# A change to a kernel

A Trainium2 kernel in Tile for eight cores. Each change is traced through the code before it is run; then its result is given, and at the end why.

## The inputs

From the reference program:

~~~python
D_MODEL = 1024
BATCH = 1
SEQ = 256
DEPTH = 1
POOL_WINDOWS = (2, 4, 8, 16)
POOL_GROUPS = 4
POOL_GC = 64
POOL_W = POOL_GROUPS * POOL_GC
M_HEADS = 4
M_DH = 64
M_W = M_HEADS * M_DH
M_CONV = 4
M_CHUNK = 128
A_HEADS = 8
A_DH = 64
A_W = A_HEADS * A_DH
MOBA_BLOCK = 256
MOBA_TOPK = 3
Q_BLOCK = 128
MIX_W = POOL_W + M_W + A_W
OFF_MQK = POOL_W
OFF_MV = OFF_MQK + 2 * M_W
OFF_MO = OFF_MV + M_W
OFF_MI = OFF_MO + M_W
OFF_MF = OFF_MI + M_HEADS
OFF_A = OFF_MF + M_HEADS
IN_W = OFF_A + 3 * A_W
D_FF = 2816
FFN_CONV = 3
EPS = 1e-6
kernel_name = 'hybrid_pool_mlstm_moba_convffn'
_drawn_inputs = setup_float32
def setup_float32(seed: int = 0) -> dict:
    key = jax.random.key(0)
    ks = jax.random.split(key, 18)
    nrm = jax.random.normal
    f32 = jnp.float32
    return {
        'x': nrm(ks[0], (BATCH, SEQ, D_MODEL), f32),
        'ln1_g': 1.0 + 0.02 * nrm(ks[1], (DEPTH, D_MODEL), f32),
        'w_in': nrm(ks[2], (DEPTH, D_MODEL, IN_W), f32) * D_MODEL ** -0.5,
        'pool_w': nrm(ks[3], (DEPTH, POOL_GROUPS, POOL_GC, POOL_GC), f32) * POOL_GC ** -0.5,
        'pool_scale': 1.0 + 0.1 * nrm(ks[4], (DEPTH, POOL_W), f32),
        'm_conv': nrm(ks[5], (DEPTH, M_CONV, 2 * M_W), f32) * M_CONV ** -0.5,
        'm_b_i': 0.1 * nrm(ks[6], (DEPTH, M_HEADS), f32),
        'm_b_f': jnp.linspace(3.0, 6.0, M_HEADS, dtype=f32)[None, :] + 0.01 * nrm(ks[7], (DEPTH, M_HEADS), f32),
        'm_norm_g': 1.0 + 0.02 * nrm(ks[8], (DEPTH, M_W), f32),
        'a_q_g': 1.0 + 0.02 * nrm(ks[9], (DEPTH, A_DH), f32),
        'a_k_g': 1.0 + 0.02 * nrm(ks[10], (DEPTH, A_DH), f32),
        'w_out': nrm(ks[11], (DEPTH, MIX_W, D_MODEL), f32) * MIX_W ** -0.5,
        'ln2_g': 1.0 + 0.02 * nrm(ks[12], (DEPTH, D_MODEL), f32),
        'w_up': nrm(ks[13], (DEPTH, D_MODEL, 2 * D_FF), f32) * D_MODEL ** -0.5,
        'ffn_conv': nrm(ks[14], (DEPTH, FFN_CONV, 2 * D_FF), f32) * FFN_CONV ** -0.5,
        'w_down': nrm(ks[15], (DEPTH, D_FF, D_MODEL), f32) * D_FF ** -0.5,
    }
def setup_float32(seed=0):
    import zlib
    import numpy as np
    out = dict(_drawn_inputs(seed))
    spreads = {}
    factors = {'ln1_g': 3.854,
     'm_b_i': 195.212,
     'm_norm_g': 29.081,
     'a_q_g': 8.0,
     'a_k_g': 8.0,
     'ln2_g': 4.284}
    for name, (base, spread) in spreads.items():
        noise = np.random.default_rng([zlib.crc32(name.encode()), seed]).standard_normal(out[name].shape)
        drawn = base * np.exp(spread * noise) if base else spread * noise
        out[name] = __import__('jax').numpy.asarray(drawn.astype(out[name].dtype))
    for name, factor in factors.items():
        out[name] = (out[name] * factor).astype(out[name].dtype)
    return out
def setup_inputs():
    return {k: jnp.asarray(v).astype(jnp.bfloat16) for k, v in setup_float32(0).items()}
~~~

## The kernel

This version passes the check below.

~~~python
import numpy as np
import ml_dtypes
import concourse.bass as bass
from concourse import mybir
dt = mybir.dt
F32, BF, F32R = dt.float32, dt.bfloat16, dt.float32r
AF = mybir.ActivationFunctionType
OP = mybir.AluOpType
AX = mybir.AxisListType
ALL = ("core_a", "core_b", "hbm")
EPS = 1e-6
NEG = -1e30
WARM1, WARM2, WARM3 = 4, 2, 4
GROUPS = [list(range(8))]
def input_shard_spec():
    return {"w_out": (None, None, ALL), "w_down": (None, ALL, None)}
def _consts():
    i = np.arange(128)
    upper = (i[:, None] <= i[None, :]).astype(np.float32)
    mask_e = np.where(i[:, None] <= i[None, :], 0.0, NEG)
    mask_l = np.where(i[None, :] <= i[:, None], 0.0, NEG)
    return np.concatenate([-upper, -mask_e, mask_l], axis=1).astype(ml_dtypes.bfloat16)
def _pool_mats():
    out = np.zeros((4, 128, 384), np.float32)
    for g, w in enumerate((2, 4, 8, 16)):
        a = np.zeros((256, 256), np.float32)
        for t in range(256):
            lo = max(t + 1 - w, 0)
            a[t, lo:t + 1] = 1.0 / (t + 1 - lo)
            a[t, t] -= 1.0
        out[g, :, 0:256] = a[:, 0:128].T
        out[g, :, 256:384] = a[128:256, 128:256].T
    return out.reshape(512, 384).astype(ml_dtypes.bfloat16)
def kernel(tc, ins, outs):
    nc = tc.nc
    with tc.sbuf_pool(name="sb", bufs=1) as sb, tc.psum_pool(name="ps", bufs=1) as ps:
        with tc.manual_schedule():
            _emit(nc, tc, sb, ps, ins, outs[0])
def _emit(nc, tc, sb, ps, ins, out):
    x, w_in, w_up = ins["x"][0], ins["w_in"][0], ins["w_up"][0]
    cb_dram = nc.inline_tensor(_consts(), name="cb_const")
    pm_dram = nc.inline_tensor(_pool_mats(), name="pm_const")
    V, A, T, G = nc.vector, nc.scalar, nc.tensor, nc.gpsimd
    def S(shape, dtype, name):
        return sb.tile(shape, dtype, name=name)
    def P(shape, dtype, name, bank):
        return ps.tile(shape, dtype, name=name, tag="b%d" % bank)
    mix_all = [S([128, 8, 128], BF, "mix_all%d" % t) for t in range(2)]
    x1_all = [S([128, 8, 128], BF, "x1_all%d" % t) for t in range(2)]
    ssq_all = [S([128, 8, 1], F32, "ssq_all%d" % t) for t in range(2)]
    a2a_in = [S([128, 8, 128], BF, "a2a_in%d" % t) for t in range(2)]
    fin = [S([128, 8, 128], BF, "fin%d" % t) for t in range(2)]
    a2h = [S([128, 8, 64], BF, "a2h%d" % h) for h in range(2)]
    ones_b = S([128, 128], BF, "ones_b")
    idt = S([128, 128], BF, "idt")
    V.memset(idt[:], 1.0)
    V.memset(ones_b[:], 1.0)
    xs = S([128, 2, 1024], BF, "xs")
    cb = S([128, 384], BF, "cb")
    rowa = S([8, 128], BF, "rowa")
    rowb = S([6, 128], BF, "rowb")
    rowc = S([3, 128], BF, "rowc")
    frow = S([64, 352], BF, "frow")
    wg = S([128, 8, 8], BF, "wg")
    wqk = S([128, 8, 128], BF, "wqk")
    wm = S([128, 8, 128], BF, "wm")
    wv = S([128, 8, 224], BF, "wv")
    b8 = S([128, 8], BF, "b8")
    pw = S([128, 128], BF, "pw")
    pm = S([128, 384], BF, "pm")
    xo = S([128, 2, 128], BF, "xo")
    V.memset(rowb[:], 0.0)
    V.memset(pw[:], 0.0)
    V.memset(rowc[:], 0.0)
    nc.sync.dma_start(out=xs[:, 0], in_=x[0:128, :])
    nc.sync.dma_start(out=rowa[:], in_=ins["ln1_g"][0].rearrange("(k p) -> k p", p=128))
    nc.sync.dma_start(out=xs[:, 1], in_=x[128:256, :])
    A.preload_act_table_set("natural_log_exp_and_others")
    ap = A.partition_id()
    ah = ap // 2
    A.dma_start(out=wm[:, :, 0:64], in_=w_in[:, bass.ds(ah * 64 + 256, 64)].rearrange("(k p) d -> p k d", p=128))
    A.dma_start(out=wm[:, :, 64:128], in_=w_in[:, bass.ds(ah * 64 + 512, 64)].rearrange("(k p) d -> p k d", p=128))
    nc.sync.dma_start(out=wg[:], in_=w_in[:, 1280:1288].rearrange("(k p) d -> p k d", p=128))
    sp = nc.sync.partition_id()
    sh = sp // 2
    def wload(dst, off, n):
        nc.sync.dma_start(out=dst, in_=w_in[:, bass.ds(off, n)].rearrange("(k p) d -> p k d", p=128))
    nc.sync.dma_start(out=rowb[0:4, :].rearrange("j (a d) -> j a d", a=2),
                      in_=ins["m_conv"][0].rearrange("j (a d) -> j a d", a=2)[:, :, bass.ds(sh * 64, 64)])
    wload(wqk[:, :, 0:64], sp * 64 + 1288, 64)
    wload(wqk[:, :, 64:128], sp * 64 + 1800, 64)
    wload(wv[:, :, 64:128], sh * 64 + 768, 64)
    wload(wv[:, :, 0:64], sp * 64 + 2312, 64)
    wload(wv[:, :, 128:160], sp * 32 + 1024, 32)
    wload(wv[:, :, 160:224], sh * 64, 64)
    G.affine_select(out=idt[:], in_=idt[:], pattern=[[1, 128]], compare_op=OP.is_equal, fill=0.0, base=0, channel_multiplier=-1)
    G.dma_start(out=rowb[4:5, 0:64], in_=ins["a_q_g"][:, :])
    G.dma_start(out=rowb[5:6, 0:64], in_=ins["a_k_g"][:, :])
    G.dma_start(out=cb[:], in_=cb_dram[:])
    G.dma_start(out=b8[:, 0:4], in_=ins["m_b_i"][:, :].to_broadcast([128, 4]))
    G.dma_start(out=b8[:, 4:8], in_=ins["m_b_f"][:, :].to_broadcast([128, 4]))
    G.memset(frow[:], 0.0)
    gp = G.partition_id()
    gh = gp // 2
    fc = ins["ffn_conv"][0]
    G.dma_start(out=frow[0:3, :], in_=fc[:, bass.ds(gp * 352, 352)])
    G.dma_start(out=frow[32:35, :], in_=fc[:, bass.ds(gp * 352 + 2816, 352)])
    G.dma_start(out=rowc[0:1, 0:32], in_=ins["pool_scale"][:, bass.ds(gp * 32, 32)])
    G.dma_start(out=rowc[1:2, 0:32], in_=ins["m_norm_g"][:, bass.ds(gp * 32, 32)])
    G.dma_start(out=rowc[2:3, :], in_=ins["ln2_g"][:, bass.ds(gp * 128, 128)])
    G.dma_start(out=pm[:], in_=pm_dram[bass.ds(gh * 128, 128), :])
    G.dma_start(out=pw[0:64, 64:96], in_=ins["pool_w"][0].rearrange("g c d -> (g c) d")[bass.ds(gh * 64, 64), bass.ds((gp % 2) * 32, 32)])
    wo = S([128, 8, 128], BF, "wo")
    wod = ins["w_out"][0]
    nc.sync.dma_start(out=wo[0:64], in_=wod[512:1024].rearrange("(r p) d -> p r d", p=64))
    nc.sync.dma_start(out=wo[64:96], in_=wod[0:256].rearrange("(r p) d -> p r d", p=32))
    nc.sync.dma_start(out=wo[96:128], in_=wod[256:512].rearrange("(r p) d -> p r d", p=32))
    wu = S([128, 8, 2, 352], BF, "wu")
    for a in range(2):
        nc.sync.dma_start(out=wu[:, :, a, :], in_=w_up[:, bass.ds(sp * 352 + 2816 * a, 352)].rearrange("(k p) d -> p k d", p=128))
    wd = S([128, 3, 1024], BF, "wd")
    nones = S([128, 128], F32, "nones")
    zpad = S([128, 259], BF, "zpad")
    vz = S([128, 2, 384], BF, "vz")
    hm = S([128, 2, 128], BF, "hm")
    blk = S([128, 128], BF, "blk")
    psc = S([128, 1], F32, "psc")
    zer = S([128, 128], F32, "zer")
    epsc = S([128, 1], F32, "epsc")
    us = S([128, 3, 2, 258], BF, "us")
    V.memset(nones[:], -1.0)
    V.memset(zpad[:, 0:3], 0.0)
    V.memset(vz[:, :, 64:128], 0.0)
    V.memset(vz[:, :, 192:193], 1.0)
    V.memset(vz[:, :, 320:384], 0.0)
    V.memset(hm[:], 0.0)
    V.memset(blk[:], 0.0)
    V.memset(blk[0:64, 0:64], 1.0)
    V.memset(blk[64:128, 64:128], 1.0)
    V.memset(psc[0:64], 1.0)
    V.memset(zer[:], 0.0)
    V.memset(us[:, :, :, 0:2], 0.0)
    V.memset(epsc[:], EPS)
    lneps = S([128, 1], F32, "lneps")
    V.memset(lneps[:], float(np.log(64 * EPS)))
    I_b, mE, mL = idt[:], cb[:, 128:256], cb[:, 256:384]
    cf = S([128, 256], F32, "cf")
    I_f, nU_f = cf[:, 0:128], cf[:, 128:256]
    Ir = S([128, 128], F32R, "Ir")
    V.tensor_copy(cf[:, 0:128], I_b)
    V.tensor_copy(Ir[:], I_b)
    vp = V.partition_id()
    vh = vp // 2
    vo = (vp % 2) * 32
    dmy = P([128, 512], F32, "dmy", 7)
    def dummy(n, w=512):
        for _ in range(n):
            T.matmul(dmy[:, 0:w], ones_b[:], ones_b[:, 0:1].to_broadcast([128, w]), start=True, stop=True)
    def rsqrt(dst, src, scale=1.0, bias=0.0):
        A.activation(dst, src, AF.Ln, scale=scale, bias=bias)
        A.activation(dst, dst, AF.Exp, scale=-0.5)
    cc_cm = tc.collective(replica_groups=GROUPS, shared_outs=[b[:] for b in mix_all + x1_all + ssq_all + a2a_in[0:1] + a2h + fin], sems=12)
    cc = cc_cm.__enter__()
    s_mix, s_x1, s_a2a, s_fin, s_ssq, s_h = [cc.sems[2 * i:2 * i + 2] for i in range(6)]
    dummy(5)
    ssx = S([128, 2], F32, "ssx")
    junk = S([128, 1024], BF, "junk")
    junk2 = S([128, 2], F32, "junk2")
    junkv = S([128, 512], BF, "junkv")
    ssx0 = S([128, 2], F32, "ssx0")
    pxD = [[P([128, 4, 128], BF, "pxT%d0" % t, (0, 2)[t]), P([128, 3 - t, 128], BF, "pxT%d1" % t, (1, 6)[t])] for t in range(2)]
    pxA = [P([128, 1 + t, 128], BF, "pxA%d" % t, (4, 3)[t]) for t in range(2)]
    xT = S([128, 2, 8, 128], BF, "xT")
    cola = S([128, 8], F32, "cola")
    colb = S([128, 6], F32, "colb")
    colc = S([128, 3], F32, "colc")
    fcol = S([128, 3, 64], F32, "fcol")
    ptra = P([128, 8], BF, "ptra", 5)
    V.scalar_tensor_tensor(junkv[:], xs[:, 0, 0:512], 1.0, xs[:, 0, 0:512], OP.mult, OP.mult, accum_out=ssx0[:, 0:1])
    for t in range(2):
        for k in range(8):
            n = 7 - t
            dst = pxA[t][:, k - n] if k >= n else pxD[t][k // 4][:, k % 4]
            T.transpose(dst, xs[:, t, k * 128:k * 128 + 128], I_b)
            if t == 0 and k == 3:
                T.transpose(ptra[:], rowa[:], I_b[0:8, 0:8])
                V.tensor_copy(cola[:], ptra[:])
        if t == 0:
            A.activation(junk[:, 0:512], xs[:, 0, 512:1024], AF.Square, accum_out=ssx0[:, 1:2])
        else:
            A.activation(junk[:], xs[:, t], AF.Square, accum_out=ssx[:, t:t + 1])
        for h in range(2):
            n = (4, 3 - t)[h]
            V.tensor_tensor(xT[:, t, 4 * h:4 * h + n], pxD[t][h][:],
                            cola[:, 4 * h:4 * h + n].unsqueeze(2).to_broadcast([128, n, 128]), OP.mult)
        if t == 0:
            V.tensor_tensor(ssx[:, 0:1], ssx0[:, 0:1], ssx0[:, 1:2], OP.add)
    for t in range(2):
        for k in range(7 - t, 8):
            A.activation(xT[:, t, k], pxA[t][:, k - 7 + t], AF.Copy, scale=cola[:, k:k + 1])
    r = S([128, 2], F32R, "r")
    A.activation(junk2[:], ssx[:], AF.Ln, scale=1.0 / 1024, bias=epsc[:])
    A.activation(r[:], junk2[:], AF.Exp, scale=-0.5)
    pg = P([128, 2, 8], F32, "pg", 3)
    for t in range(2):
        for k in range(8):
            T.matmul(pg[:, t], xT[:, t, k], wg[:, k], start=k == 0, stop=k == 7)
        if t == 0:
            ptrb = P([128, 6], BF, "ptrb", 5)
            T.transpose(ptrb[:], rowb[:], I_b[0:6, 0:6])
    V.tensor_copy(colb[:], ptrb[:])
    diag = S([128, 4, 128], BF, "diag")
    V.tensor_scalar(diag[:, 0], I_b, colb[:, 0:1], None, OP.mult)
    prbc = P([128, 256], F32, "prbc", 6)
    for t in range(2):
        T.matmul(prbc[:, t * 128:t * 128 + 128], r[:, t:t + 1].to_broadcast([128, 128]), Ir[:], start=True, stop=True)
    rbc = S([128, 256], F32, "rbc")
    A.copy(rbc[:], prbc[:])
    A.copy(xo[:], xs[:, :, bass.ds(ap * 128, 128)])
    gz = S([128, 2, 2], F32, "gz")
    V.tensor_tensor(gz[:].unsqueeze(3), pg[:].rearrange("p t (a h) -> p t a h", a=2)[:, :, :, bass.ds(vh, 1)],
                    r[:].bitcast(F32).unsqueeze(2).unsqueeze(3).to_broadcast([128, 2, 2, 1]), OP.mult)
    V.tensor_tensor(gz[:].unsqueeze(3), gz[:].unsqueeze(3),
                    b8[:].rearrange("p (a h) -> p a h", a=2)[:, :, bass.ds(vh, 1)].unsqueeze(1).to_broadcast([128, 2, 2, 1]), OP.add)
    gi, gf = gz[:, :, 0], gz[:, :, 1]
    for j in range(1, 2):
        V.tensor_scalar(diag[:, j], I_b, colb[:, j:j + 1], None, OP.mult)
    gqk = S([64, 1], F32, "gqk")
    V.tensor_scalar(gqk[:], colb[0:64, 4:5], colb[0:64, 5:6], 0.125, OP.mult, OP.mult)
    tl = S([128, 2], F32, "tl")
    V.scalar_tensor_tensor(tl[:], gf, -1.0, gf, OP.mult, OP.min)
    for j in range(2, 4):
        V.tensor_scalar(diag[:, j], I_b, colb[:, j:j + 1], None, OP.mult)
    A.activation(tl[:], tl[:], AF.Exp)
    A.activation(tl[:], tl[:], AF.Ln, bias=1.0)
    pzT = P([128, 256], F32, "pzT", 0)
    for k in range(8):
        T.matmul(pzT[:], wm[:, k], xT[:, :, k], start=k == 0, stop=k == 7)
    V.tensor_copy(cf[:, 128:256], cb[:, 0:128])
    lf = S([128, 2], F32, "lf")
    V.scalar_tensor_tensor(lf[:], gf, 0.0, tl[:], OP.min, OP.subtract)
    V.tensor_tensor(zpad[:, 3:259], pzT[:], rbc[:], OP.mult)
    rf = r[:].bitcast(F32)
    eps64 = S([128, 2], BF, "eps64")
    negr = S([128, 2], F32, "negr")
    V.tensor_scalar(eps64[:], ssx[:], EPS / 16, 64 * EPS * EPS, OP.mult, OP.add)
    V.tensor_scalar(negr[:], rf, -1.0, None, OP.mult)
    pqk = P([128, 256], F32, "pqk", 2)
    for k in range(8):
        T.matmul(pqk[:], wqk[:, k], xT[:, :, k], start=k == 0, stop=k == 7)
    pgc = P([128, 2], F32, "pgc", 3)
    T.matmul(pgc[:], nU_f, lf[:], start=True, stop=False, skip_group_check=True)
    T.matmul(pgc[:, 1:2], nones[:], lf[:, 0:1], start=False, stop=True, skip_group_check=True)
    pc = P([128, 256], F32, "pc", 6)
    for j in range(4):
        T.matmul(pc[:], diag[:, j], zpad[:, j:j + 256], start=j == 0, stop=j == 3)
    sqk = S([128, 256], BF, "sqk")
    A.activation(sqk[:], pqk[:], AF.Square)
    ng = S([128, 2], F32, "ng")
    acol = S([128, 2], F32, "acol")
    V.tensor_tensor(acol[:], gi, pgc[:], OP.add)
    V.tensor_copy(ng[:], pgc[:])
    ec = S([128, 256], F32, "ec")
    A.activation(ec[:], pc[:], AF.Exp, scale=-1.0)
    A.activation(ec[:], ec[:], AF.Ln, bias=1.0)
    pab = [P([128, 128], F32, "pab%d" % t, (5, 0)[t]) for t in range(2)]
    for t in range(2):
        T.matmul(pab[t][:], acol[:, t:t + 1].to_broadcast([128, 128]), I_f, start=True, stop=True)
    M = S([128, 256], F32, "M")
    V.tensor_tensor_scan(M[:, 0:128], zer[:], pab[0][:], 0.0, OP.max, OP.max)
    V.tensor_tensor_scan(M[:, 128:256], zer[:], pab[1][:], M[:, 127:128], OP.max, OP.max)
    E = S([128, 3, 128], F32, "E")
    G.tensor_scalar(E[:, 1], M[:, 128:256], acol[:, 0:1], 0.0, OP.subtract, OP.max)
    V.scalar_tensor_tensor(E[:, 2], M[:, 128:256], acol[:, 1:2], mE, OP.subtract, OP.max)
    V.scalar_tensor_tensor(E[:, 0], M[:, 0:128], acol[:, 0:1], mE, OP.subtract, OP.max)
    fd = S([128, 18, 128], BF, "fd")
    def taps(eng, aj, ms):
        for m in ms:
            mc = 96 if m == 2 else 128
            for a, j in aj:
                eng.tensor_scalar(fd[0:mc, a * 9 + j * 3 + m, 0:mc], I_b[0:mc, 0:mc], fcol[0:mc, m, 32 * a + j:32 * a + j + 1], None, OP.mult)
    AJ = [(a, j) for a in range(2) for j in range(3)]
    pz = P([128, 2, 160], F32, "pz", 4)
    pz2c = P([128, 132], F32, "pz2", 7)
    pz2, ptrc = pz2c[:, 0:128].rearrange("p (t f) -> p t f", t=2), pz2c[:, 128:131]
    def proj(dst, lo, hi, ts):
        for t in ts:
            for k in range(8):
                T.matmul(dst[:, t], xT[:, t, k], wv[:, k, lo:hi], start=k == 0, stop=k == 7)
    psk = P([128, 256], F32, "psk", 1)
    for t in range(2):
        T.matmul(psk[:, t * 128:t * 128 + 128], eps64[:, t:t + 1].to_broadcast([128, 128]), I_b, start=t == 0, stop=False, skip_group_check=True)
    T.matmul(psk[:], blk[:], sqk[:], start=False, stop=True, skip_group_check=True)
    proj(pz, 0, 160, [0])
    pfr = P([128, 3, 64], BF, "pfr", 5)
    for m in range(3):
        mc = 96 if m == 2 else 128
        T.transpose(pfr[0:mc, m], frow[:, m * 128:m * 128 + mc], I_b[0:64, 0:64])
    proj(pz, 0, 160, [1])
    rk = S([128, 256], F32, "rk")
    A.activation(ec[:], ec[:], AF.Exp, scale=-1.0)
    rsqrt(rk[:], psk[:], 1.0 / 64)
    A.copy(fcol[:, 0:2], pfr[:, 0:2])
    A.copy(fcol[0:96, 2], pfr[0:96, 2])
    mq = S([64, 256], BF, "mq")
    mk = S([64, 256], BF, "mk")
    V.tensor_tensor(mq[:], pc[0:64], ec[0:64], OP.mult)
    V.scalar_tensor_tensor(mk[:], pc[64:128], 0.125, ec[64:128], OP.mult, OP.mult)
    qT = S([64, 256], F32R, "qT")
    kT = S([64, 256], F32R, "kT")
    V.tensor_tensor(kT[:], pqk[64:128], rk[64:128], OP.mult)
    V.scalar_tensor_tensor(qT[:], pqk[0:64], gqk[:], rk[0:64], OP.mult, OP.mult)
    va = vz[:, :, 0:128]
    A.activation(E[:], E[:], AF.Exp, scale=-1.0)
    eo = S([128, 2, 32], F32, "eo")
    eD = S([128, 2], F32, "eD")
    for t in range(2):
        A.activation(vz[:, t, 0:256].rearrange("p (w d) -> p w d", w=2)[:, :, 0:64], pz[:, t, 0:128].rearrange("p (w d) -> p w d", w=2),
                     AF.Copy, scale=rf[:, t:t + 1])
    for t in range(2):
        A.activation(eo[:, t], pz[:, t, 128:160], AF.Exp, scale=negr[:, t:t + 1])
    A.activation(eo[:], eo[:], AF.Ln, bias=1.0)
    A.activation(eo[:], eo[:], AF.Exp, scale=-1.0)
    taps(G, AJ[0:3], [0])
    pmc = P([128, 2], F32, "pmc", 3)
    for t in range(2):
        T.matmul(pmc[:, t:t + 1], M[0:1, t * 128:t * 128 + 128], nones[0:1, 0:1], start=True, stop=True)
    pqkm = P([128, 3, 128], F32, "pqkm", 0)
    T.matmul(pqkm[:, 0:2].rearrange("p a b -> p (a b)"), mk[:, 0:128], mq[:], start=True, stop=True)
    T.matmul(pqkm[:, 2], mk[:, 128:256], mq[:, 128:256], start=True, stop=True)
    pS = [P([128, 256], F32, "pS0", 6), P([128, 256], F32, "pS1", 1)]
    for t in range(2):
        n = 128 * (t + 1)
        T.matmul(pS[t][:, n - 128:n], I_b, mL, start=True, stop=False, skip_group_check=True)
        T.matmul(pS[t][:, 0:n], qT[:, t * 128:t * 128 + 128], kT[:, 0:n], start=False, stop=True, skip_group_check=True)
    nmax = S([128, 2], F32, "nmax")
    nmt = S([128, 2], F32, "nmt")
    W = S([128, 3, 128], BF, "W")
    V.tensor_tensor(nmt[:], pmc[:], ng[:], OP.add)
    V.tensor_tensor(W[:], pqkm[:], E[:], OP.mult)
    V.tensor_scalar(nmt[:], nmt[:], 40.0, -34.0, OP.min, OP.max)
    V.tensor_reduce(nmax[:, 0:1], pS[0][:, 0:128], AX.X, OP.max, negate=True)
    V.tensor_reduce(nmax[:, 1:2], pS[1][:], AX.X, OP.max, negate=True)
    pn = P([128, 2, 65], F32, "pn", 3)
    T.matmul(pn[:, 0], W[:, 0], vz[:, 0, 128:193], start=True, stop=True)
    T.matmul(pn[:, 1], W[:, 1], vz[:, 0, 128:193], start=True, stop=False)
    T.matmul(pn[:, 1], W[:, 2], vz[:, 1, 128:193], start=False, stop=True)
    T.matmul(ptrc, rowc[:], I_b[0:3, 0:3], start=True, stop=True, skip_group_check=True)
    proj(pz2, 160, 224, [0, 1])
    sqn = S([128, 2, 65], F32, "sqn")
    rsum = S([128, 2], F32, "rsum")
    Pm = S([128, 2, 256], BF, "Pm")
    rinv = S([128, 2], F32, "rinv")
    dg = S([128, 2, 128], BF, "dg")
    nsq = S([128, 2], F32, "nsq")
    hr = S([128, 2], F32, "hr")
    dT = S([128, 256], BF, "dT")
    PT = S([128, 3, 128], BF, "PT")
    mixT = [S([128, 128], BF, "mixT%d" % t) for t in range(2)]
    A.activation(eD[:], nmt[:], AF.Exp, scale=2.0, bias=lneps[:])
    A.activation(Pm[:, 0, 0:128], pS[0][:, 0:128], AF.Exp, bias=nmax[:, 0:1], accum_out=rsum[:, 0:1])
    A.activation(sqn[:], pn[:], AF.Square)
    A.activation(Pm[:, 1], pS[1][:], AF.Exp, bias=nmax[:, 1:2], accum_out=rsum[:, 1:2])
    dmy = P([128, 512], F32, "dmy1", 4)
    dummy(1)
    pPT = [P([128, 128], F32, "pPT0", 2), P([128, 2, 128], F32, "pPT1", 6)]
    V.reciprocal(rinv[:, 0:1], rsum[:, 0:1])
    V.tensor_scalar(dg[:, 0], I_b, rinv[:, 0:1], None, OP.mult)
    T.matmul(pPT[0][:], Pm[:, 0, 0:128], dg[:, 0], start=True, stop=True)
    dummy(1)
    V.tensor_reduce(nsq[:], sqn[:, :, 0:64], AX.X, OP.add)
    for t in range(2):
        A.activation(vz[:, t, 256:320], pz2[:, t], AF.Copy, scale=rf[:, t:t + 1])
    pd = P([128, 256], F32, "pd", 0)
    T.matmul(pd[:], vz[:, 0, 256:384], pm[:, 0:256], start=True, stop=False)
    T.matmul(pd[:, 128:256], vz[:, 1, 256:384], pm[:, 256:384], start=False, stop=True)
    V.scalar_tensor_tensor(hr[:], sqn[:, :, 64], 64 * EPS, eD[:], OP.mult, OP.max)
    V.reciprocal(rinv[:, 1:2], rsum[:, 1:2])
    V.tensor_tensor(hr[:], hr[:], nsq[:], OP.add)
    V.tensor_scalar(dg[:, 1], I_b, rinv[:, 1:2], None, OP.mult)
    T.matmul(pPT[1][:, 0], Pm[:, 1, 0:128], dg[:, 1], start=True, stop=True)
    T.matmul(pPT[1][:, 1], Pm[:, 1, 128:256], dg[:, 1], start=True, stop=True)
    A.activation(hr[:], hr[:], AF.Ln, scale=1.0 / 64)
    A.copy(PT[:, 0], pPT[0][:])
    A.activation(hr[:], hr[:], AF.Exp, scale=-0.5)
    V.tensor_copy(psc[64:96], ptrc[0:32, 0:1])
    V.tensor_copy(psc[96:128], ptrc[0:32, 1:2])
    V.tensor_copy(colc[:, 2:3], ptrc[:, 2:3])
    pmx = [P([128, 128], F32, "pmx%d" % t, (5, 1)[t]) for t in range(2)]
    T.matmul(pmx[0][:], va[:, 0], PT[:, 0], start=True, stop=False)
    A.copy(dT[:], pd[:])
    A.copy(PT[:, 1:3], pPT[1][:])
    for t in range(2):
        V.scalar_tensor_tensor(hm[:, t, 96:128], pn[:, t, bass.ds(vo, 32)], hr[:, t:t + 1], eo[:, t], OP.mult, OP.mult)
    T.matmul(pmx[0][:], pw[:], dT[:, 0:128], start=False, stop=False)
    T.matmul(pmx[0][:], hm[:, 0], I_b, start=False, stop=True)
    T.matmul(pmx[1][:], pw[:], dT[:, 128:256], start=True, stop=False)
    T.matmul(pmx[1][:], va[:, 0], PT[:, 1], start=False, stop=False)
    T.matmul(pmx[1][:], va[:, 1], PT[:, 2], start=False, stop=False)
    T.matmul(pmx[1][:], hm[:, 1], I_b, start=False, stop=True)
    V.tensor_scalar(mixT[0][:], pmx[0][:], psc[:], None, OP.mult)
    A.activation(mixT[1][:], pmx[1][:], AF.Copy, scale=psc[:])
    HT = range(2)
    for t in HT:
        cc.remote_dma_broadcast_einops(mix_all[t][:], mixT[t][:], remote_sem=s_mix[t], repeat="R p f -> S p R f")
    V.memset(wd[0:1, 0, 0:1], 0.0)
    wdd = ins["w_down"][0]
    nc.sync.dma_start(out=wd[:, 0], in_=wdd[0:128])
    taps(V, AJ[0:3], [1])
    taps(V, AJ, [2])
    px1 = [P([128, 128], F32, "px1_%d" % t, 5 + t) for t in HT]
    for t in HT:
        T.matmul(px1[t][:], xo[:, t], I_b, start=True, stop=False, skip_group_check=True)
    dmy = P([128, 512], F32, "dmy3", 4)
    dummy(WARM1)
    x1g = [S([128, 128], BF, "x1g%d" % t) for t in HT]
    x1q = [S([128, 128], BF, "x1q%d" % t) for t in HT]
    x1f = S([128, 2, 128], F32R, "x1f")
    pss = P([128, 2], F32, "pss", 3)
    pf = P([128, 2, 128], F32, "pf", 7)
    ssq = [S([128, 1], F32, "ssq%d" % t) for t in HT]
    for t in HT:
        cc.wait_inc(s_mix[t], 16, acquire=[mix_all[t][:]])
        for k in range(8):
            T.matmul(px1[t][:], wo[:, k], mix_all[t][:, k], start=False, stop=k == 7, skip_group_check=True)
        V.tensor_scalar(x1g[t][:], px1[t][:], colc[:, 2:3], None, OP.mult)
        cc.remote_dma_broadcast_einops(x1_all[t][:], x1g[t][:], remote_sem=s_x1[t], repeat="R p f -> S p R f")
        A.activation(x1q[t][:], px1[t][:], AF.Square)
        A.copy(x1f[:, t], px1[t][:])
    dummy(WARM2)
    for t in HT:
        T.matmul(pss[:, t:t + 1], x1q[t][:], ones_b[:, 0:1], start=True, stop=True)
        V.tensor_copy(ssq[t][:], pss[:, t:t + 1])
        cc.remote_dma_broadcast_einops(ssq_all[t][:], ssq[t][:], remote_sem=s_ssq[t], repeat="R p f -> S p R f")
        T.matmul(pf[:, t, 0:128 - 64 * t], x1f[:, t], Ir[:, 0:128 - 64 * t], start=t == 0, stop=False, skip_group_check=True)
        dummy(1, 256 * (2 - t))
    act = S([128, 3, 256], BF, "act")
    sg = S([128, 3, 128], F32, "sg")
    dn = [S([128, 8, 128], BF, "dn%d" % t) for t in HT]
    res = [S([128, 128], BF, "res%d" % t) for t in HT]
    r2 = [S([128, 1], F32R, "r2_%d" % t) for t in HT]
    q2 = [S([128, 1], F32, "q2_%d" % t) for t in HT]
    r2bc = [S([128, 128], F32, "r2bc%d" % t) for t in HT]
    V.memset(wd[0:1, 1:3, 0:1], 0.0)
    nc.sync.dma_start(out=wd[:, 1], in_=wdd[128:256])
    nc.sync.dma_start(out=wd[0:96, 2], in_=wdd[256:352])
    pu, pcv, pdn = {}, {}, {}
    u1 = S([128, 3, 128], F32, "u1")
    def mcs(m):
        return 96 if m == 2 else 128
    def norm(t):
        V.tensor_reduce(q2[t][:], ssq_all[t][:].rearrange("p r t -> p t r"), AX.X, OP.add)
        A.activation(q2[t][:], q2[t][:], AF.Ln, scale=1.0 / 1024, bias=epsc[:])
        A.activation(r2[t][:], q2[t][:], AF.Exp, scale=-0.5)
    def bcast(t):
        pr2 = P([128, 128], F32, "pr2_%d" % t, 3 + t)
        T.matmul(pr2[:], r2[t][:].to_broadcast([128, 128]), Ir[:], start=True, stop=True)
        V.tensor_copy(r2bc[t][:], pr2[:])
    def up(t, m, aa=(0, 1)):
        if 0 in aa:
            pu[t, m] = P([128, 2, 128], F32, "pu%d%d" % (t, m), m)
        for a in aa:
            for k in range(8):
                T.matmul(pu[t, m][0:mcs(m), a], wu[:, k, a, m * 128:m * 128 + mcs(m)], x1_all[t][:, k], start=k == 0, stop=k == 7)
    def scale(t, m):
        mc = mcs(m)
        for aa in ((slice(0, 1), slice(1, 2)) if (t, m) == (1, 2) else (slice(0, 2),)):
            n = aa.stop - aa.start
            V.tensor_tensor(us[0:mc, m, aa, 2 + 128 * t:130 + 128 * t], pu[t, m][0:mc, aa],
                            r2bc[t][0:mc].unsqueeze(1).to_broadcast([mc, n, 128]), OP.mult)
    on_pe = ((0, 2), (1, 2))
    def conv(t, m):
        mc = mcs(m)
        for a in range(1 + ((t, m) in on_pe)):
            pcv[t, m, a] = P([128, 128], F32, "pcv%d%d%d" % (t, m, a), 3 + (m + a) % 2)
            for j in range(3):
                T.matmul(pcv[t, m, a][0:mc], fd[0:mc, a * 9 + j * 3 + m, 0:mc], us[0:mc, m, a, 128 * t + j:128 * t + j + 128], start=j == 0, stop=j == 2)
        A.activation(sg[0:mc, m], pcv[t, m, 0][0:mc], AF.Silu)
    def tap(t, m):
        mc = mcs(m)
        if (t, m) not in on_pe:
            A.activation(u1[0:mc, m], us[0:mc, m, 1, 128 * t:128 * t + 128], AF.Copy, scale=fcol[0:mc, m, 32:33])
            for j in (1, 2):
                V.scalar_tensor_tensor(u1[0:mc, m], us[0:mc, m, 1, 128 * t + j:128 * t + j + 128], fcol[0:mc, m, 32 + j:33 + j], u1[0:mc, m], OP.mult, OP.add)
    def gate(t, m):
        mc = mcs(m)
        V.tensor_tensor(act[0:mc, m, t * 128:t * 128 + 128], sg[0:mc, m], pcv[t, m, 1][0:mc] if (t, m) in on_pe else u1[0:mc, m], OP.mult)
    dn1 = S([128, 2, 8, 64], BF, "dn1h")
    def down(t, m, nn=None):
        mc = mcs(m)
        for n in nn or range(2 + 2 * t):
            if m == 0:
                pdn[t, n] = P([128, 512 // (1 + t)], F32, "pdn%d%d" % (t, n), ((5, 6), (0, 1, 5, 6))[t][n])
            if t == 0:
                rhs = wd[0:mc, m, n * 512:n * 512 + 512]
            else:
                rhs = wd[0:mc, m].rearrange("p (c h j) -> p h c j", c=8, h=2)[:, n // 2, 4 * (n % 2):4 * (n % 2) + 4]
            T.matmul(pdn[t, n][:], act[0:mc, m, t * 128:t * 128 + 128], rhs, start=m == 0, stop=m == 2)
    def scatter0():
        for n in range(2):
            A.copy(dn[0][:, 4 * n:4 * n + 4], pdn[0, n][:].rearrange("p (c f) -> p c f", c=4))
        cc.remote_dma_broadcast_einops(a2a_in[0][:], dn[0][:], remote_sem=s_a2a[0], rearrange="R p S f -> S p R f")
    def scatter1():
        for h in range(2):
            for n in range(2):
                dst, src = dn1[:, h, 4 * n:4 * n + 4], pdn[1, 2 * h + n][:].rearrange("p (c f) -> p c f", c=4)
                if n == 0:
                    V.tensor_copy(dst, src)
                else:
                    A.copy(dst, src)
            cc.remote_dma_broadcast_einops(a2h[h][:], dn1[:, h], remote_sem=s_a2a[1] if h == 0 else s_h[0], rearrange="R p S f -> S p R f")
    def total0():
        cc.wait_inc(s_a2a[0], 16, acquire=[a2a_in[0][:]])
        for k in range(8):
            T.matmul(pf[:, 0], I_b, a2a_in[0][:, k], start=False, stop=k == 7, skip_group_check=True)
        V.tensor_copy(res[0][:], pf[:, 0])
        cc.remote_dma_broadcast_einops(fin[0][:], res[0][:], remote_sem=s_fin[0], repeat="R p f -> S p R f")
    res1 = [S([128, 64], BF, "res1%d" % h) for h in range(2)]
    def total1():
        pfh = [pf[:, 1, 0:64], pfb[:]]
        for h in range(2):
            cc.wait_inc(s_a2a[1] if h == 0 else s_h[0], 16, acquire=[a2h[h][:]])
            for k in range(8):
                T.matmul(pfh[h], I_b, a2h[h][:, k], start=False, stop=k == 7, skip_group_check=True)
            V.tensor_copy(res1[h][:], pfh[h])
            cc.remote_dma_broadcast_einops(fin[1][:, :, 64 * h:64 * h + 64], res1[h][:], remote_sem=s_fin[1] if h == 0 else s_h[1], repeat="R p f -> S p R f")
    def store(t):
        if t == 0:
            cc.wait_inc(s_fin[0], 16, acquire=[fin[0][:]])
        else:
            for h in range(2):
                cc.wait_inc(s_fin[1] if h == 0 else s_h[1], 16, acquire=[fin[1][:, :, 64 * h:64 * h + 64]])
        nc.sync.dma_start(out=out[0, t * 128:t * 128 + 128, :], in_=fin[t][:].rearrange("p r f -> p (r f)"))
    cc.wait_inc(s_x1[0], 16, acquire=[x1_all[0][:]])
    up(0, 0)
    for t in HT:
        cc.wait_inc(s_ssq[t], 16, acquire=[ssq_all[t][:]])
        norm(t)
    up(0, 1, (0,))
    bcast(0)
    up(0, 1, (1,))
    cc.wait_inc(s_x1[1], 16, acquire=[x1_all[1][:]])
    A.preload_act_table_set("silu_and_others")
    scale(0, 0)
    bcast(1)
    up(0, 2)
    scale(0, 1)
    tap(0, 0)
    conv(0, 0)
    scale(0, 2)
    up(1, 0)
    gate(0, 0)
    tap(0, 1)
    conv(0, 1)
    scale(1, 0)
    gate(0, 1)
    conv(0, 2)
    up(1, 1)
    gate(0, 2)
    down(0, 0)
    down(0, 1)
    tap(1, 0)
    scale(1, 1)
    tap(1, 1)
    conv(1, 0)
    gate(1, 0)
    down(0, 2)
    up(1, 2)
    scatter0()
    conv(1, 1)
    scale(1, 2)
    gate(1, 1)
    down(1, 0, (0, 1, 2))
    conv(1, 2)
    down(1, 0, (3,))
    down(1, 1)
    gate(1, 2)
    down(1, 2)
    scatter1()
    total0()
    store(0)
    dmy = P([128, 512], F32, "dmy2", 2)
    pfb = P([128, 64], F32, "pfb", 3)
    T.matmul(pfb[:], x1f[:, 1], Ir[:, 64:128], start=True, stop=False, skip_group_check=True)
    dummy(WARM3)
    total1()
    store(1)
    cc_cm.__exit__(None, None, None)
~~~

## The check

Each version is built for the chip and then run in the instruction-level simulator with its race detector on. The run must end, and the outputs must be finite and agree with the reference within bounds. A version can fail by a data race, a semaphore race, a deadlock, NaN or inf, wrong values, a read of memory that it has not written, or a refusal by the build. The simulator fills memory that was never written with NaN and refuses most reads of bytes that still belong to an earlier tile. Tile gives a tile its slot at its first write; tiles of one tag take their slots in the order in which the code first writes them, while other ready work may be reordered; a deadlock over slots is found when the kernel is built.

## Change 1, to the kernel above

~~~diff
--- before.py
+++ after.py
@@ -270,9 +270,9 @@
     V.tensor_tensor_scan(M[:, 0:128], zer[:], pab[0][:], 0.0, OP.max, OP.max)
     V.tensor_tensor_scan(M[:, 128:256], zer[:], pab[1][:], M[:, 127:128], OP.max, OP.max)
     E = S([128, 3, 128], F32, "E")
-    G.tensor_scalar(E[:, 1], M[:, 128:256], acol[:, 0:1], 0.0, OP.subtract, OP.max)
-    V.scalar_tensor_tensor(E[:, 2], M[:, 128:256], acol[:, 1:2], mE, OP.subtract, OP.max)
-    V.scalar_tensor_tensor(E[:, 0], M[:, 0:128], acol[:, 0:1], mE, OP.subtract, OP.max)
+    Em = S([128, 2, 128], F32, "Em")
+    G.tensor_tensor(Em[:, 1], M[:, 128:256], mE, OP.max)
+    V.tensor_tensor(Em[:, 0], M[:, 0:128], mE, OP.max)
     fd = S([128, 18, 128], BF, "fd")
     def taps(eng, aj, ms):
         for m in ms:
@@ -292,16 +292,13 @@
         T.matmul(psk[:, t * 128:t * 128 + 128], eps64[:, t:t + 1].to_broadcast([128, 128]), I_b, start=t == 0, stop=False, skip_group_check=True)
     T.matmul(psk[:], blk[:], sqk[:], start=False, stop=True, skip_group_check=True)
     proj(pz, 0, 160, [0])
-    pfr = P([128, 3, 64], BF, "pfr", 5)
-    for m in range(3):
-        mc = 96 if m == 2 else 128
-        T.transpose(pfr[0:mc, m], frow[:, m * 128:m * 128 + mc], I_b[0:64, 0:64])
     proj(pz, 0, 160, [1])
     rk = S([128, 256], F32, "rk")
     A.activation(ec[:], ec[:], AF.Exp, scale=-1.0)
     rsqrt(rk[:], psk[:], 1.0 / 64)
-    A.copy(fcol[:, 0:2], pfr[:, 0:2])
-    A.copy(fcol[0:96, 2], pfr[0:96, 2])
+    A.activation(E[:, 0], Em[:, 0], AF.Exp, scale=-1.0, bias=acol[:, 0:1])
+    A.activation(E[:, 1], M[:, 128:256], AF.Exp, scale=-1.0, bias=acol[:, 0:1])
+    A.activation(E[:, 2], Em[:, 1], AF.Exp, scale=-1.0, bias=acol[:, 1:2])
     mq = S([64, 256], BF, "mq")
     mk = S([64, 256], BF, "mk")
     V.tensor_tensor(mq[:], pc[0:64], ec[0:64], OP.mult)
@@ -311,7 +308,6 @@
     V.tensor_tensor(kT[:], pqk[64:128], rk[64:128], OP.mult)
     V.scalar_tensor_tensor(qT[:], pqk[0:64], gqk[:], rk[0:64], OP.mult, OP.mult)
     va = vz[:, :, 0:128]
-    A.activation(E[:], E[:], AF.Exp, scale=-1.0)
     eo = S([128, 2, 32], F32, "eo")
     eD = S([128, 2], F32, "eD")
     for t in range(2):
@@ -319,34 +315,37 @@
                      AF.Copy, scale=rf[:, t:t + 1])
     for t in range(2):
         A.activation(eo[:, t], pz[:, t, 128:160], AF.Exp, scale=negr[:, t:t + 1])
-    A.activation(eo[:], eo[:], AF.Ln, bias=1.0)
-    A.activation(eo[:], eo[:], AF.Exp, scale=-1.0)
-    taps(G, AJ[0:3], [0])
     pmc = P([128, 2], F32, "pmc", 3)
     for t in range(2):
         T.matmul(pmc[:, t:t + 1], M[0:1, t * 128:t * 128 + 128], nones[0:1, 0:1], start=True, stop=True)
     pqkm = P([128, 3, 128], F32, "pqkm", 0)
     T.matmul(pqkm[:, 0:2].rearrange("p a b -> p (a b)"), mk[:, 0:128], mq[:], start=True, stop=True)
     T.matmul(pqkm[:, 2], mk[:, 128:256], mq[:, 128:256], start=True, stop=True)
+    T.matmul(ptrc, rowc[:], I_b[0:3, 0:3], start=True, stop=True, skip_group_check=True)
+    proj(pz2, 160, 224, [0])
     pS = [P([128, 256], F32, "pS0", 6), P([128, 256], F32, "pS1", 1)]
-    for t in range(2):
+    def score(t):
         n = 128 * (t + 1)
         T.matmul(pS[t][:, n - 128:n], I_b, mL, start=True, stop=False, skip_group_check=True)
         T.matmul(pS[t][:, 0:n], qT[:, t * 128:t * 128 + 128], kT[:, 0:n], start=False, stop=True, skip_group_check=True)
+    score(0)
+    proj(pz2, 160, 224, [1])
     nmax = S([128, 2], F32, "nmax")
     nmt = S([128, 2], F32, "nmt")
     W = S([128, 3, 128], BF, "W")
+    V.tensor_tensor(W[:], pqkm[:], E[:], OP.mult)
     V.tensor_tensor(nmt[:], pmc[:], ng[:], OP.add)
-    V.tensor_tensor(W[:], pqkm[:], E[:], OP.mult)
+    V.tensor_reduce(nmax[:, 0:1], pS[0][:, 0:128], AX.X, OP.max, negate=True)
     V.tensor_scalar(nmt[:], nmt[:], 40.0, -34.0, OP.min, OP.max)
-    V.tensor_reduce(nmax[:, 0:1], pS[0][:, 0:128], AX.X, OP.max, negate=True)
-    V.tensor_reduce(nmax[:, 1:2], pS[1][:], AX.X, OP.max, negate=True)
+    V.tensor_tensor(vz[:, :, 256:320], pz2, rf.unsqueeze(2).to_broadcast([128, 2, 64]), OP.mult)
     pn = P([128, 2, 65], F32, "pn", 3)
     T.matmul(pn[:, 0], W[:, 0], vz[:, 0, 128:193], start=True, stop=True)
     T.matmul(pn[:, 1], W[:, 1], vz[:, 0, 128:193], start=True, stop=False)
     T.matmul(pn[:, 1], W[:, 2], vz[:, 1, 128:193], start=False, stop=True)
-    T.matmul(ptrc, rowc[:], I_b[0:3, 0:3], start=True, stop=True, skip_group_check=True)
-    proj(pz2, 160, 224, [0, 1])
+    score(1)
+    pd = P([128, 256], F32, "pd", 0)
+    T.matmul(pd[:], vz[:, 0, 256:384], pm[:, 0:256], start=True, stop=False)
+    T.matmul(pd[:, 128:256], vz[:, 1, 256:384], pm[:, 256:384], start=False, stop=True)
     sqn = S([128, 2, 65], F32, "sqn")
     rsum = S([128, 2], F32, "rsum")
     Pm = S([128, 2, 256], BF, "Pm")
@@ -357,39 +356,43 @@
     dT = S([128, 256], BF, "dT")
     PT = S([128, 3, 128], BF, "PT")
     mixT = [S([128, 128], BF, "mixT%d" % t) for t in range(2)]
+    A.activation(sqn[:], pn[:], AF.Square)
+    A.activation(Pm[:, 0, 0:128], pS[0][:, 0:128], AF.Exp, bias=nmax[:, 0:1], accum_out=rsum[:, 0:1])
+    A.activation(eo[:], eo[:], AF.Ln, bias=1.0)
     A.activation(eD[:], nmt[:], AF.Exp, scale=2.0, bias=lneps[:])
-    A.activation(Pm[:, 0, 0:128], pS[0][:, 0:128], AF.Exp, bias=nmax[:, 0:1], accum_out=rsum[:, 0:1])
-    A.activation(sqn[:], pn[:], AF.Square)
+    V.tensor_reduce(nsq[:], sqn[:, :, 0:64], AX.X, OP.add)
+    V.tensor_reduce(nmax[:, 1:2], pS[1][:], AX.X, OP.max, negate=True)
     A.activation(Pm[:, 1], pS[1][:], AF.Exp, bias=nmax[:, 1:2], accum_out=rsum[:, 1:2])
+    V.reciprocal(rinv[:, 0:1], rsum[:, 0:1])
     dmy = P([128, 512], F32, "dmy1", 4)
     dummy(1)
+    V.scalar_tensor_tensor(hr[:], sqn[:, :, 64], 64 * EPS, eD[:], OP.mult, OP.max)
+    V.tensor_scalar(dg[:, 0], I_b, rinv[:, 0:1], None, OP.mult)
+    V.tensor_tensor(hr[:], hr[:], nsq[:], OP.add)
     pPT = [P([128, 128], F32, "pPT0", 2), P([128, 2, 128], F32, "pPT1", 6)]
-    V.reciprocal(rinv[:, 0:1], rsum[:, 0:1])
-    V.tensor_scalar(dg[:, 0], I_b, rinv[:, 0:1], None, OP.mult)
     T.matmul(pPT[0][:], Pm[:, 0, 0:128], dg[:, 0], start=True, stop=True)
     dummy(1)
-    V.tensor_reduce(nsq[:], sqn[:, :, 0:64], AX.X, OP.add)
-    for t in range(2):
-        A.activation(vz[:, t, 256:320], pz2[:, t], AF.Copy, scale=rf[:, t:t + 1])
-    pd = P([128, 256], F32, "pd", 0)
-    T.matmul(pd[:], vz[:, 0, 256:384], pm[:, 0:256], start=True, stop=False)
-    T.matmul(pd[:, 128:256], vz[:, 1, 256:384], pm[:, 256:384], start=False, stop=True)
-    V.scalar_tensor_tensor(hr[:], sqn[:, :, 64], 64 * EPS, eD[:], OP.mult, OP.max)
-    V.reciprocal(rinv[:, 1:2], rsum[:, 1:2])
-    V.tensor_tensor(hr[:], hr[:], nsq[:], OP.add)
-    V.tensor_scalar(dg[:, 1], I_b, rinv[:, 1:2], None, OP.mult)
-    T.matmul(pPT[1][:, 0], Pm[:, 1, 0:128], dg[:, 1], start=True, stop=True)
-    T.matmul(pPT[1][:, 1], Pm[:, 1, 128:256], dg[:, 1], start=True, stop=True)
     A.activation(hr[:], hr[:], AF.Ln, scale=1.0 / 64)
-    A.copy(PT[:, 0], pPT[0][:])
+    A.activation(eo[:], eo[:], AF.Exp, scale=-1.0)
     A.activation(hr[:], hr[:], AF.Exp, scale=-0.5)
     V.tensor_copy(psc[64:96], ptrc[0:32, 0:1])
     V.tensor_copy(psc[96:128], ptrc[0:32, 1:2])
     V.tensor_copy(colc[:, 2:3], ptrc[:, 2:3])
+    V.reciprocal(rinv[:, 1:2], rsum[:, 1:2])
+    V.tensor_copy(dT[:], pd[:])
+    V.tensor_scalar(dg[:, 1], I_b, rinv[:, 1:2], None, OP.mult)
+    A.copy(PT[:, 0], pPT[0][:])
+    pfr = P([128, 3, 64], BF, "pfr", 7)
+    for m in range(3):
+        mc = 96 if m == 2 else 128
+        T.transpose(pfr[0:mc, m], frow[:, m * 128:m * 128 + mc], I_b[0:64, 0:64])
+    T.matmul(pPT[1][:, 0], Pm[:, 1, 0:128], dg[:, 1], start=True, stop=True)
+    T.matmul(pPT[1][:, 1], Pm[:, 1, 128:256], dg[:, 1], start=True, stop=True)
     pmx = [P([128, 128], F32, "pmx%d" % t, (5, 1)[t]) for t in range(2)]
     T.matmul(pmx[0][:], va[:, 0], PT[:, 0], start=True, stop=False)
-    A.copy(dT[:], pd[:])
     A.copy(PT[:, 1:3], pPT[1][:])
+    A.copy(fcol[:, 0:2], pfr[:, 0:2])
+    A.copy(fcol[0:96, 2], pfr[0:96, 2])
     for t in range(2):
         V.scalar_tensor_tensor(hm[:, t, 96:128], pn[:, t, bass.ds(vo, 32)], hr[:, t:t + 1], eo[:, t], OP.mult, OP.mult)
     T.matmul(pmx[0][:], pw[:], dT[:, 0:128], start=False, stop=False)
@@ -406,7 +409,7 @@
     V.memset(wd[0:1, 0, 0:1], 0.0)
     wdd = ins["w_down"][0]
     nc.sync.dma_start(out=wd[:, 0], in_=wdd[0:128])
-    taps(V, AJ[0:3], [1])
+    taps(V, AJ[0:3], [0, 1])
     taps(V, AJ, [2])
     px1 = [P([128, 128], F32, "px1_%d" % t, 5 + t) for t in HT]
     for t in HT:
~~~

### Trace

1. Hunks in order.
 - Hunk 1: three subtract/max ops on `E` become two max ops into a new `Em` [128,2,128] F32.
 - Hunk 2: the `pfr` transposes leave bank 5, the `fcol` copies leave, and three Exp activations fill `E` with bias `acol`.
 - Hunk 3: the joint Exp over `E` goes.
 - Hunk 4: the `eo` Ln/Exp and `taps(G, ...)` go. `ptrc` and `proj(pz2)` move up, `score(t)` is interleaved, the `vz[:, :, 256:320]` scaling becomes one Vector op, and `pd` (bank 0) moves up.
 - Hunk 5: Scalar and Vector ops are reordered, `dT` moves to Vector, and `pfr` returns on bank 7 with its copies late.
 - Hunk 6: `taps(V, AJ[0:3], [0, 1])`.

2. Is the new `E` the same function? `_consts` stores `-mask_e` at columns 128:256, so `mE` is 0 where i<=j and +1e30 where i>j. Old: exp(-max(M-acol, mE)). New: exp(acol - max(M, mE)).
 - Masked entries: exponent about acol-1e30, so exp gives 0 either way.
 - Open entries: the scan starts at 0.0 and takes max with `zer` and `pab`, so M>=0 and max(M,0)=M. M at column j covers acol of every row i<=j, hence acol-M<=0 and the old max with 0 changed nothing beyond rounding.
 - Slot 1 has keys of block 0 and queries of block 1: M[:,128:256] continues from `M[:, 127:128]`, so it covers acol column 0 too. Slot 2 uses `Em[:, 1]` with `acol[:, 1:2]`, slot 0 `Em[:, 0]` with `acol[:, 0:1]`. The indices match the removed lines, and no overflow arises.

3. Are the new operands legal? `G.tensor_tensor(Em[:, 1], M[:, 128:256], mE, OP.max)` has SBUF operands only; the rule in the Trainium skill's PSUM page that GpSimd cannot touch PSUM is kept. F32 with bf16 goes through the fp32 elementwise path. The Vector twin reads two SBUF inputs both starting at partition 0, so the different-quadrant hang does not apply. The activations take [128,1] F32 biases. `Em` is fully written: half 1 by GpSimd, half 0 by Vector, each read once by Scalar afterwards. All three `E` slots are written before `W`. `Em` adds 1 KiB per partition, small growth.

4. Bank 5 and bank 7 order. Bank 5 is now `ptra`, `ptrb`, `pab0`, `pmx0`, `px1_0`. Bank 7 is `dmy`, `pz2`, `pfr`, `pf`. Can `pfr` take bank 7? Its first write waits for the last readers of `pz2c`: the `vz` scaling, two `psc` copies and `V.tensor_copy(colc[:, 2:3], ptrc[:, 2:3])`. All of them stand above the `pfr` transposes. `pf` then waits for the two `A.copy(fcol...)`, which also stand above it. No late reader of a retired tile exists.

5. Could that wait close a cycle? Vector up to the `colc` copy runs: `W`, `nmt`, `nmax0`, clamp, `vz`, `nsq`, `nmax1`, `rinv0`, `hr`, `dg0`, `hr` add, `psc` twice, `colc`.
 - `W` needs `pqkm` and `E`; `nmax0` needs score(0); `vz` needs both proj calls. All these matmuls precede `pn` on TensorE.
 - `nsq` needs `sqn`, the first Scalar op of that group, which needs `pn`; `pn` needs `W` and the release of `pmc` by the `nmt` add, both earlier on Vector.
 - `nmax1` needs score(1), issued straight after `pn`.
 - `hr` needs `eD`, which sits on Scalar behind `sqn`, `Pm0` and the `eo` Ln. `Pm0` needs `nmax0`, which is earlier.
 None waits on a transpose or a `pPT` matmul, so TensorE may stand at `pfr` safely.

6. The rest of the queues. TensorE's `pd` needs `vz` and bank 0, freed when `W` has read `pqkm`; both are earlier on Vector than anything that needs `pd`. `dummy(1)` on bank 4 waits for `pz`, last read by the first `eo` Exp, well above. `pPT0` (bank 2) waits for `pqk`, read by the `kT`/`qT` ops. `pPT1` (bank 6) waits for `pS0`, last read by `Pm0`; `dg1` needs `rinv1`, after `Pm1`'s `rsum`. Scalar's `PT[:, 0]` copy waits on `pPT0`, issued before `pfr`. Then `pmx0` runs, `PT[:, 1:3]` is copied, and `fcol` is copied. `pmx1` (bank 1) waits for `pS1`, read by `nmax1` and `Pm1`. The chain has no back edge.

7. Accumulation bits. In bank 7, does interleaving `score(0)` between the two projections lose a sum? `score(0)` writes bank 6. `ptrc` is a complete group; t=0 completes its eight matmuls before t=1's start clears the bank's bits. The PSUM page says the start clears bits, not data, so columns 0:64 and 128:131 survive. In `score(1)` the start covers 128:256; columns 0:128 then have clear bits and are overwritten by q·k, as intended. `pd`: start over 0:256, then an add into 128:256; no other start in bank 0 falls between. The `pfr` transposes meet no open group in bank 7.

8. The `vz` scaling: `V.tensor_tensor(vz[:, :, 256:320], pz2, rf.unsqueeze(2).to_broadcast([128, 2, 64]), OP.mult)`. Output, `pz2` and the broadcast are all [128,2,64], and just one input is in PSUM. `rf` is a bitcast F32 view defined before this point. Columns 320:384 keep the memset zeros, so `pd`'s stationary 256:384 is complete on first read.

9. `eo`: Exp per t, then Ln with bias 1, then Exp with scale -1, in that order, before `hm`. `hr`: stt, add, Ln, Exp, in order, before `hm`. `eD` reads the clamped `nmt`. `dT` is copied by Vector from PSUM after `pd` and before `pw` multiplies it. All Scalar functions are Exp, Ln, Square or Copy, ahead of the Silu preload.

10. Did removing `taps(G, ...)` leave `fd` entries unwritten? The new call writes a=0, j=0..2, m=0 and 1; the next writes both a for m=2. `conv` reads a=0 for every m and a=1 only in `on_pe`, which is m=2. `fcol[:, 0:2]` and `fcol[0:96, 2]` are copied by Scalar before these Vector taps, and m=2 uses 96 rows on both sides. `tap` reads `fcol` later still.

11. Weighing. No fault was found. The riskiest new access is `pfr` in bank 7 behind `pz2c`; the `colc` copy placed above the transposes closes it. The remaining doubt is builder acceptance of the mixed-dtype max on GpSimd, on which the Trainium skill does not say more. The forecast is a pass.

Verdict before the run: it passes the check (chance of passing: 90 in 100).

### Result

The version was refused by the build.

~~~text
AssertionError: tensor_tensor on nc.gpsimd: max with in0 dt.float32, in1 dt.bfloat16 and out dt.float32 has no Pool-engine datapath: with a floating-point out the Pool engine runs only pow, or add, subtract and mult on floating-point inputs (neuron-cc: NCC_IBIR766 "the Pool engine only supports pow/add/subtract/mult for float TensorTensor", or NCC_IXCG966 / NCC_IXCG083 when in0 is a 32- or 64-bit integer); use nc.vector.tensor_tensor
~~~

## Trying a fix

The build refuses a tensor_tensor on nc.gpsimd: op max, in0 float32, in1 bfloat16, out float32. The line is G.tensor_tensor(Em[:, 1], M[:, 128:256], mE, OP.max): M and Em are F32, and mE is a slice of the BF tile cb. For a floating-point out the Pool engine offers only pow, or add, subtract and mult on floating-point inputs, so max is the fault and a float32 mask would not cure it. The removed G line was a tensor_scalar, another instruction; the change set the fault off by giving Pool a two-tensor max. One repair is to supply max(M, mE) for query block 1 on an engine that has it. Vector does, as the next line already does for block 0. No other printed line gives Pool a tensor_tensor.

~~~diff
--- before.py
+++ after.py
@@ -272,5 +272,5 @@
     E = S([128, 3, 128], F32, "E")
     Em = S([128, 2, 128], F32, "Em")
-    G.tensor_tensor(Em[:, 1], M[:, 128:256], mE, OP.max)
+    V.tensor_tensor(Em[:, 1], M[:, 128:256], mE, OP.max)
     V.tensor_tensor(Em[:, 0], M[:, 0:128], mE, OP.max)
     fd = S([128, 18, 128], BF, "fd")
~~~

The same max now runs on Vector, as its twin for Em[:, 0] does. Both SBUF inputs start at partition 0, so the quadrant hang stays out. The op needs only M and cb, so it adds no wait on Scalar or TensorE and closes no cycle; no tile or byte is added. A second fault behind the build refusal could still show, chiefly in the reordered PSUM tiles of bank 7, but their readers precede the next first writes. Chance of passing: 91 in 100.

The patched version passed the check.

The run confirms that max on Vector removes the refusal and that no second fault stood behind it in the check; the patched version was not run on a chip. The patch cures the fault. It gives up Pool's share of the mask work and keeps the rest of the change. The reordered queues and bank 7 passed only together, so no single hunk is proven alone.

## Why change 1 failed

The rule comes from the build's message: an engine's instruction is accepted only with an operation that the engine runs for it, and a Pool tensor_tensor with a floating-point output has no max. Before the change, Pool took its max inside `G.tensor_scalar(E[:, 1], M[:, 128:256], acol[:, 0:1], 0.0, OP.subtract, OP.max)`, another instruction, which the build accepted.

On a chip. The build refuses this version, so no program exists and nothing reaches a chip.

The trace in hindsight. Step 3 went wrong: "F32 with bf16 goes through the fp32 elementwise path." It checked memory space, dtypes and start partitions and assumed that any elementwise operation is available on GpSimd. The operation itself was never checked against the engine. The GPSIMD page names a tensor_tensor add and an fp32 elementwise path, and its engine-selection table sends elementwise max to VectorE for speed; neither licenses max on Pool.

What the printed code shows is that the hunk turns a Pool tensor_scalar into a Pool tensor_tensor with `OP.max`, a pair that no line of the passing kernel has. That novelty was visible; the refusal itself needs the builder's rule.

Step 11 put its doubt on this very line but on the mixed dtypes, and ranked `pfr` in bank 7 as riskier. The message's limit is on the operation for a floating-point output, and mixed dtypes were no fault on Vector, where the patched line keeps the same F32 and BF inputs.

Step 2's algebra holds. Step 4's list for bank 5 stops at `px1_0` and leaves out the later `pdn00` and `pdn12`, which the change does not touch. The run did not contradict the conclusions of the bank and queue steps: the patched version differs from the refused one only in the engine of one line.

To carry over. When a change puts a tensor_tensor on GpSimd, check the ALU operation against the engine as well as the memory and partitions: with a floating-point output the build's message allows only pow, or add, subtract and mult on floating-point inputs, and an accepted tensor_scalar with max does not vouch for it.
